# A change to a kernel

A Trainium2 kernel in Tile. Each change is traced through the code before it is run; then its result is given, and at the end why.

## The inputs

From the reference program:

~~~python
D_MODEL = 1024
BATCH = 1
SEQ = 256
DEPTH = 1
SSD_EXPAND = 2
SSD_D_INNER = SSD_EXPAND * D_MODEL
SSD_HEAD_DIM = 64
SSD_N_HEADS = SSD_D_INNER // SSD_HEAD_DIM
SSD_N_GROUPS = 4
SSD_HEADS_PER_GROUP = SSD_N_HEADS // SSD_N_GROUPS
SSD_D_STATE = 128
SSD_CONV_WIDTH = 4
SSD_CONV_DIM = SSD_D_INNER + 2 * SSD_N_GROUPS * SSD_D_STATE
DT_MIN = 0.001
DT_MAX = 0.1
A_MIN = 1.0
A_MAX = 16.0
RET_N_HEADS = 8
RET_QK_HEAD_DIM = D_MODEL // RET_N_HEADS
RET_V_HEAD_DIM = 2 * RET_QK_HEAD_DIM
RET_QK_DIM = RET_N_HEADS * RET_QK_HEAD_DIM
RET_V_DIM = RET_N_HEADS * RET_V_HEAD_DIM
ROPE_BASE = 10000.0
MAX_POS_OFFSET = 4096
CHUNK = 128
FFN_DIM = 2816
FFN_RESIDUAL_WEIGHT = 0.5
N_MOD = 9
EPS = 1e-6
MIX_IN_SIZES = (SSD_D_INNER, SSD_CONV_DIM, SSD_N_HEADS, RET_QK_DIM, RET_QK_DIM,
                RET_V_DIM, RET_V_DIM, D_MODEL, D_MODEL)
MIX_IN_DIM = sum(MIX_IN_SIZES)
kernel_name = "hybrid_ssd_retention_macaron_adaln"
~~~

The reference program's inputs, by name, type and shape:

~~~text
x: float32 [1, 256, 1024]
c: float32 [1, 1024]
positions: int32 [1, 256]
ada_w: float32 [1, 1024, 9216]
ada_b: float32 [1, 9216]
norm_ffn1_w: float32 [1, 1024]
ffn1_w_in: float32 [1, 1024, 5632]
ffn1_w_out: float32 [1, 2816, 1024]
norm_mix_w: float32 [1, 1024]
mix_w_in: float32 [1, 1024, 13344]
mix_gate_b: float32 [1, 2048]
ssd_conv_w: float32 [1, 4, 3072]
ssd_conv_b: float32 [1, 3072]
ssd_dt_bias: float32 [1, 32]
ssd_a_log: float32 [1, 32]
ssd_d: float32 [1, 32]
ssd_norm_w: float32 [1, 2048]
ret_norm_w: float32 [1, 2048]
w_br_ssd: float32 [1, 2048, 1024]
w_br_ret: float32 [1, 2048, 1024]
mix_w_out: float32 [1, 1024, 1024]
norm_ffn2_w: float32 [1, 1024]
ffn2_w_in: float32 [1, 1024, 5632]
ffn2_w_out: float32 [1, 2816, 1024]
norm_final_w: float32 [1024]
~~~

## The kernel

This version passes the check below. Parts that the changes do not touch are left out, as marked.

~~~python
import math
from contextlib import ExitStack
import numpy as np
import concourse.bacc as bacc
import concourse.bass as bass
import concourse.tile as tile
from concourse import mybir
from concourse._compat import with_exitstack
from concourse.bass_utils import run_bass_kernel_spmd
F32 = mybir.dt.float32
F32R = mybir.dt.float32r
I32 = mybir.dt.int32
AF = mybir.ActivationFunctionType
ALU = mybir.AluOpType
P = 128
T = 256
D = 1024
KD = D // P
FFN = 2816
NF = FFN // P
DI = 2048
NH = 32
EPS = 1e-6
N_MOD = 9
C_Z, C_XS, C_B, C_C, C_DT = 0, 2048, 4096, 4608, 5120
C_Q, C_K, C_V, C_G, C_GS, C_GR = 5152, 6176, 7200, 9248, 11296, 12320
MIX_IN = 13344
V_N1, V_N2, V_N3, V_AB = 0, 8, 16, 24
V_CW, V_CB = 96, 192
V_GB, V_SN, V_RN = 216, 232, 248
V_DS, V_DTB, V_AL = 264, 280, 312
N_VEC = 344
U_ROW = 320
HALVES_AT = {"still": (6, 1056), "alike": (48, 1072), "moved": (26, 1050),
            "first": (1072, 10)}
K_TRI, K_M = 0, 128
K_INV, K_SGN = 256, 257
N_CONST = 258
H_ID, H_N1, H_AB = KD * T, KD * T + P, KD * T + P + KD
N_HEAD = H_AB + 2 * KD
STAGE_BUFS = 4
HALF_BUFS = 4
SLOTS = 17
WIDE_BUFS = 5
F1 = 8
ORDER = (
# ... lines 47 to 56 left out
def constants():
    c = np.zeros((P, N_CONST), np.float32)
    i = np.arange(P)
    c[:, K_TRI:K_TRI + P] = i[:, None] <= i[None, :]
    c[:, K_M:K_M + P] = 1.0 / D
    c[:, K_INV] = 10000.0 ** (-(i % 64) / 64.0)
    c[:, K_SGN] = np.where(i < 64, -1.0, 1.0)
    lg = np.log1p(-np.exp2(-5.0 - np.arange(8)))
    rel = np.arange(T)[None, :] - i[:, None]
    dm = np.where(rel >= 0, np.exp(lg[:, None, None] * np.maximum(rel, 0)), 0.0) * P ** -0.5
    dm = np.ascontiguousarray(dm.transpose(1, 0, 2).reshape(P, 8 * T)).astype(np.float32)
    return c, dm
@with_exitstack
def layer(ctx: ExitStack, tc: tile.TileContext, a, out, packing):
    nc = tc.nc
    pe, act, dve = nc.tensor, nc.scalar, nc.vector
    cst = ctx.enter_context(tc.tile_pool(name="cst", bufs=1))
    wp = ctx.enter_context(tc.tile_pool(name="wp", bufs=1))
    sp = ctx.enter_context(tc.tile_pool(name="sp", bufs=1))
    dp = ctx.enter_context(tc.tile_pool(name="dp", bufs=1, space=bass.MemoryType.DRAM))
    pp = ctx.enter_context(tc.tile_pool(name="pp", bufs=4, space=bass.MemoryType.PSUM))
    pm = ctx.enter_context(tc.tile_pool(name="pm", bufs=4, space=bass.MemoryType.PSUM))
    for tag, n, bufs in (("am", KD, 2), ("g", KD, 2), ("eb", 4, 1), ("gap", 8, 1)):
        sp.tile([P, n], F32, tag=tag, name=tag, bufs=bufs)
    uid = [0]
    def nm(s):
        uid[0] += 1
        return f"{s}_{uid[0]}"
    def proj_ps():
        return pp.tile([P, 2, T], F32, tag="proj", name=nm("proj"))
    def misc_ps():
        return pm.tile([P, 512], F32, tag="misc", name=nm("misc"))
    def stage():
        return wp.tile([P, 2048], F32, tag="wst", name=nm("wst"), bufs=STAGE_BUFS)
    used = {}
    def fetch(st, w, lay):
        n, at_ = st.shape[1], used.get(w, 0)
        used[w] = at_ + P * n
        packing.append((w, at_, n, lay))
        nc.sync.dma_start(st, a[w][at_:at_ + P * n].rearrange("(p n) -> p n", p=P))
    def load(w, r0, nk, c0, ncol):
        st = stage()[:, :nk * ncol]
        fetch(st, w, lambda m: m[r0:r0 + nk * P, c0:c0 + ncol].reshape(nk, P, ncol)
              .transpose(1, 0, 2))
        return st.rearrange("p (k n) -> p k n", k=nk)
    def weight_halves(kind="still"):
        t = wp.tile([P, 2048 + 64], F32R, tag="wh", name=nm("wh"), bufs=HALF_BUFS)
        return tuple(t[:, at_:at_ + 1024] for at_ in HALVES_AT[kind])
    def half(v, kind="still"):
        nk, n = v.shape[1], v.shape[2]
        hi, lo = weight_halves(kind)
        hi = hi[:, :nk * n].rearrange("p (k n) -> p k n", k=nk)
        lo = lo[:, :nk * n].rearrange("p (k n) -> p k n", k=nk)
        act.copy(hi, v)
        dve.tensor_tensor(lo, v, hi.bitcast(F32), ALU.subtract)
        return hi, lo
    def split_into(hi, lo, src):
        cast = act.copy(hi, src).ins
        dve.tensor_tensor(lo, src, hi.bitcast(F32), ALU.subtract)
        return cast
    def mm3(o, l, r, first, last, skip=False, turned=False):
        if turned:
            pe.matmul(o, l[1], r[0], start=False, stop=False, skip_group_check=skip)
            pe.matmul(o, l[0], r[0], start=False, stop=False, skip_group_check=skip)
            pe.matmul(o, l[0], r[1], start=False, stop=False, skip_group_check=skip)
            return
        pe.matmul(o, l[0], r[0], start=first, stop=False, skip_group_check=skip)
        pe.matmul(o, l[0], r[1], start=False, stop=False, skip_group_check=skip)
        pe.matmul(o, l[1], r[0], start=False, stop=last, skip_group_check=skip)
    def at(pair, *idx):
        return pair[0][idx], pair[1][idx]
    def wide_at(u, kt):
        return u[2][:, kt, :], u[3][:, kt, :]
    al = slice(None)
    k = cst.tile([P, N_CONST], F32, name="k")
    head = cst.tile([P, N_HEAD], F32, name="head")
    h = head[:, :KD * T].rearrange("p (f t) -> p f t", f=KD)
    ident = head[:, H_ID:H_ID + P]
    triu = k[:, K_TRI:K_TRI + P]
    mean_m = k[:, K_M:K_M + P]
    ones = cst.tile([P, P], F32, name="ones")
    dve.memset(ones, 1.0)
    epsc = cst.tile([P, 1], F32, name="epsc")
    dve.memset(epsc, EPS)
    phase = {"load": None, "uses": []}
    def table(name):
        ins = act.preload_act_table_set(name).ins
        for u_ in phase["uses"]:
            tc.add_manual_dep(ins, u_.name, mybir.DependencyInfo(
                mybir.DependencyClass.NoSync, mybir.DependencyReason.DATA), reason="table order")
        phase.update(load=ins, uses=[])
    def lookup(*args, **kw):
        with tc.issue_after(phase["load"]):
            phase["uses"].append(act.activation(*args, **kw).ins)
    col = cst.tile([P, N_VEC], F32, name="col")
    cb = cst.tile([P, D], F32, name="cb")
    raw = cst.tile([P, N_MOD, KD], F32, name="raw")
    modc = cst.tile([P, N_MOD, KD], F32, name="modc")
    rope_c = cst.tile([P, T], F32, name="ropec")
    rope_s = cst.tile([P, T], F32, name="ropes")
    def ada_dots(st, j, f0):
        for i in range(st.shape[1]):
            dve.scalar_tensor_tensor(st[:, i, :], st[:, i, :], 1.0, cb, ALU.mult, ALU.mult,
                                     accum_out=raw[:, j, f0 + i:f0 + i + 1])
    def ada_rows(st, j, f0):
        n = st.shape[1] // D
        fetch(st, "ada_w", lambda m: m[:, j * D + f0 * P:j * D + (f0 + n) * P].T
              .reshape(n, P, D).transpose(1, 0, 2))
        return st.rearrange("p (f k) -> p f k", f=n)
    ada_room = [stage]
    def ada_piece(j, k2):
        ada_dots(ada_rows(ada_room[0](), j, 2 * k2), j, 2 * k2)
        if k2 == KD // 2 - 1:
            dve.tensor_tensor(modc[:, j, :], raw[:, j, :],
                              col[:, V_AB + j * KD:V_AB + (j + 1) * KD], ALU.add)
    ada_todo = [(j, k2) for j in (2, 4, 3, 5, 7, 6, 8) for k2 in range(KD // 2)]
    def ada_next(*which):
        if ada_todo and (not which or ada_todo[0][0] in which):
            ada_piece(*ada_todo.pop(0))
    def rstd(parts, mean):
        ps = misc_ps()
        for i, s in enumerate(parts):
            pe.matmul(ps[:, :T], mean, s, start=i == 0, stop=i == len(parts) - 1)
        rs = sp.tile([P, T], F32, tag="rs", name=nm("rs"), bufs=2)
        t = sp.tile([P, T], F32, tag="rt", name=nm("rt"), bufs=2)
        lookup(rs, ps[:, :T], AF.Ln, bias=epsc)
        lookup(rs, rs, AF.Exp, scale=-0.5)
        dve.tensor_tensor(t, rs, rs, ALU.mult)
        dve.scalar_tensor_tensor(t, ps[:, :T], EPS, t, ALU.add, ALU.mult)
# ... lines 186 to 188 left out
    def new_u():
        full = [sp.tile([P, KD, U_ROW], F32R, tag=n, name=nm(n), bufs=1) for n in ("uh", "ul")]
        return tuple(t[:, :, :T] for t in full) + tuple(t[:, :, :T + 2] for t in full)
    def u_tile(u, f, t, jsh):
        sh = modc[:, jsh, f:f + 1]
        act.activation(u[0][:, f, :], t, AF.Identity, bias=sh)
        dve.scalar_tensor_tensor(u[1][:, f, :], t, sh, u[0][:, f, :].bitcast(F32),
                                 ALU.add, ALU.subtract)
    sums = []
    def square_add(f):
        if f == 0:
            sums[:] = [sp.tile([P, T], F32, tag="ssum", name=nm("ssum"), bufs=1)]
            act.activation(sums[0], h[:, f, :], AF.Square)
            return
        sq = sp.tile([P, T], F32, tag="sq", name=nm("sq"), bufs=2)
        act.activation(sq, h[:, f, :], AF.Square)
        if f < KD - 1:
            dve.tensor_tensor(sums[0], sums[0], sq, ALU.add)
        else:
            sums.append(sq)
    def scale_col(vn, jsc):
        am = sp.tile([P, KD], F32, tag="am", name=nm("am"), bufs=2)
        dve.scalar_tensor_tensor(am, modc[:, jsc, :], 1.0, col[:, vn:vn + KD], ALU.add, ALU.mult)
        return am
    ready = []
    def modulated(ha, u, jsh, w, cols, at_kt=1, c_next=None):
        rs = []
        ps = early_project(w, cols, u, at_kt, lambda: rs.append(rstd(sums, mean_m)))
# ... lines 217 to 226 left out
        b = sp.tile([P, 4], F32, tag="eb", name=nm("eb"), bufs=1)
# ... lines 228 to 231 left out
    def early_project(w, cols, u, at_kt, between):
        sts = [load(w, 0, KD, c0, 256) for c0 in cols]
        ps = [proj_ps().rearrange("p f t -> p (f t)") for _ in range(2)]
        ps += [misc_ps() for _ in range(2)]
        for kh in range(2):
            hv = [half(st[:, 4 * kh:4 * kh + 4, :]) for st in sts]
            for kk in range(4):
                kt = 4 * kh + kk
# ... lines 240 to 243 left out
                        mm3(ps[2 * i + f][:, :T + 2], at(hv[i], al, kk, slice(f * P, (f + 1) * P)),
                            wide_at(u, kt), kt == 0, kt == KD - 1)
        return ps
    def pair_halves(w, c0):
        st = load(w, 0, KD, c0, 256)
        return [half(st[:, :, f * P:(f + 1) * P]) for f in range(2)]
    def pair_project(w, c0, u, ready=None):
        st = None if ready else load(w, 0, KD, c0, 256)
        ps = proj_ps()
        for f in range(2):
            hv = ready[f] if ready else half(st[:, :, f * P:(f + 1) * P])
            for kt in range(KD):
                mm3(ps[:, f, :], at(hv, al, kt), at(u, al, kt), kt == 0, kt == KD - 1,
                    turned=kt == 4)
        return ps
    def swiglu(fp, pg, pu, ah, alo, f0):
        n = pg.shape[1]
        s = fp.tile([P, 2, T], F32, tag="s", name=nm("s"), bufs=2)[:, :n, :]
        lookup(s, pg, AF.Silu)
        dve.tensor_tensor(s, s, pu, ALU.mult)
        split_into(ah[:, f0:f0 + n, :], alo[:, f0:f0 + n, :], s)
    def residual(jg, factor, am, ha, u, jsh):
        g = sp.tile([P, KD], F32, tag="g", name=nm("g"), bufs=2)
        dve.tensor_scalar(g, modc[:, jg, :], factor, None, ALU.mult)
        def shift():
            split_into(u[2][:, :, T:], u[3][:, :, T:],
                       modc[:, jsh, :].unsqueeze(2).broadcast_to([P, KD, 2]))
        def done(f, ps):
            if f == KD - 2:
                shift()
            dve.scalar_tensor_tensor(h[:, f, :], ps, g[:, f:f + 1], h[:, f, :], ALU.mult, ALU.add)
            square_add(f)
            act.activation(ha(f), h[:, f, :], AF.Copy, scale=am[:, f:f + 1])
            act.activation(u[0][:, f, :], h[:, f, :], AF.Copy, scale=am[:, f:f + 1])
            dve.tensor_tensor(u[1][:, f, :], ha(f), u[0][:, f, :].bitcast(F32), ALU.subtract)
        return done
    def contract(w, nk, acts, done, each=lambda: None):
        for f2 in range(KD // 2):
            ps = [proj_ps(), proj_ps()]
            for k0 in range(0, nk, 8):
                kn = min(8, nk - k0)
                st = load(w, k0 * P, kn, f2 * 256, 256)
                for f in range(2):
                    hv = half(st[:, :, f * P:(f + 1) * P])
                    for kt in range(kn):
                        mm3(ps[f][:, 0, :], at(hv, al, kt), acts(k0 + kt),
                            k0 + kt == 0, k0 + kt == nk - 1, turned=kt == 4)
                    if k0 + kn == nk:
                        done(f2 * 2 + f, ps[f][:, 0, :])
                each()
    w1 = "ffn1_w_in"
    with (tc.tile_pool(name="ep", bufs=1) as ep,
          tc.manual_schedule(engines={e.engine for e in (pe, act, dve, nc.sync)})):
        table("silu_and_others")
        crow = ep.tile([1, D], F32, name="crow")
        act.dma_start(crow, a["c"])
        for c0, c1 in ((0, 4 * T), (4 * T, N_HEAD)):
            nc.sync.dma_start(head[:, c0:c1], a["head"][:, c0:c1])
        def ada01(kt):
            st = ep.tile([P, 2 * D], F32, tag="ada", name=nm("ada"), bufs=4)
            return [ada_rows(st[:, i * D:(i + 1) * D], 1 - i, kt) for i in range(2)]
        def w01(kt):
            st = stage()
            parts = ((0,), (1,)) if kt == 0 else ((0, 1),)
            for js in parts:
                fetch(st[:, js[0] * F1 * P:(js[-1] + 1) * F1 * P], w1, lambda m, js=js: np.stack(
                    [m[kt * P:(kt + 1) * P, j * FFN:j * FFN + F1 * P] for j in js], axis=1))
            return st.rearrange("p (j n) -> p j n", j=2)
        def warm(n):
            ps = misc_ps()
            for i in range(n):
                pe.matmul(ps[:, :P], ones, ones, start=True, stop=True)
        sts, wst = [], []
        for kt in range(3):
            sts.append(ada01(kt))
            wst.append(w01(kt))
        mean1 = ep.tile([P, 1], F32, name="mean1")
        dve.memset(mean1, 1.0 / D)
        bn1 = ep.tile([P, KD], F32, name="bn1")
        cps, stat = [misc_ps() for _ in range(2)], misc_ps()
        for q in range(2):
            pe.matmul(cps[q], ones[0:1, :], crow[:, q * 512:(q + 1) * 512], start=True, stop=True)
        for i in range(2):
            sq = ep.tile([P, 4, T], F32, tag="sq2", name=nm("sq2"), bufs=2)
            act.activation(sq, h[:, 4 * i:4 * i + 4, :], AF.Square)
            lookup(cb[:, i * 512:(i + 1) * 512], cps[i], AF.Silu)
            dve.tensor_tensor(sq[:, 0:2, :], sq[:, 0:2, :], sq[:, 2:4, :], ALU.add)
            dve.tensor_tensor(sq[:, 0, :], sq[:, 0, :], sq[:, 1, :], ALU.add)
            for tt in range(2):
                pe.matmul(stat[:, tt:tt + 1], sq[:, 0, tt * P:(tt + 1) * P], mean1,
                          start=i == tt == 0, stop=i == tt == 1, skip_group_check=True)
        warm(3)
        u = new_u()
        am = sp.tile([P, KD], F32, tag="am", name=nm("am"), bufs=2)
        def halves(kt):
            return tuple(zip(*[weight_halves() for _ in range(2)]))
        def highs(kt, hw, j):
            act.copy(hw[0][j], wst[kt][:, j, :])
        def lows(kt, hw, j):
            dve.tensor_tensor(hw[1][j], wst[kt][:, j, :], hw[0][j].bitcast(F32), ALU.subtract)
        def scale_col1(kt):
            act.activation(am[:, kt:kt + 1], raw[:, 1, kt:kt + 1], AF.Identity,
                           bias=bn1[:, kt:kt + 1], scale=head[:, H_N1 + kt:H_N1 + kt + 1])
        def shift_col1(kt):
            act.activation(modc[:, 0, kt:kt + 1], raw[:, 0, kt:kt + 1], AF.Identity,
                           bias=head[:, H_AB + kt:H_AB + kt + 1])
        def normed(kt, rb):
            xn = ep.tile([P, T], F32, tag="xn", name=nm("xn"), bufs=2)
            dve.scalar_tensor_tensor(xn, h[:, kt, :], am[:, kt:kt + 1], rb, ALU.mult, ALU.mult)
            return xn
        def u_high(kt, xn):
            act.activation(u[0][:, kt, :], xn, AF.Identity, bias=modc[:, 0, kt:kt + 1])
        def u_low(kt, xn):
            dve.scalar_tensor_tensor(u[1][:, kt, :], xn, modc[:, 0, kt:kt + 1],
                                     u[0][:, kt, :].bitcast(F32), ALU.add, ALU.subtract)
        def first_mms(kt, hw):
            tiles = [(j, f) for j in range(2) for f in range(F1)]
            if kt == KD - 1:
                tiles.sort(key=lambda jf: jf[1] // 2)
            if kt < 2:
                for w, x in ((0, 0), (0, 1), (1, 0)):
                    for j, f in tiles:
                        pe.matmul(banks[f // 2][j][:, f % 2, :], hw[w][j][:, f * P:(f + 1) * P],
                                  u[x][:, kt, :], start=kt == w == x == f % 2 == 0, stop=False,
                                  skip_group_check=True)
                return
            for j, f in tiles:
                mm3(banks[f // 2][j][:, f % 2, :], at((hw[0][j], hw[1][j]), al, slice(f * P, (f + 1) * P)),
                    at(u, al, kt), False, kt == KD - 1 and f % 2 == 1, skip=True,
                    turned=kt < KD - 1 and f == 4)
        ada_dots(sts[0][0], 1, 0)
        dve.scalar_tensor_tensor(bn1, head[:, H_AB + KD:H_AB + 2 * KD], 1.0,
                                 head[:, H_N1:H_N1 + KD], ALU.add, ALU.mult)
        r = ep.tile([P, 2], F32, name="r2")
        table("sqrt_and_others")
        lookup(r, stat[:, :2], AF.Sqrt, bias=epsc)
        hw = halves(0)
        scale_col1(0)
        highs(0, hw, 0)
        dve.reciprocal(r, r)
        dg = ep.tile([P, 2, P], F32, name="dg")
        dve.tensor_tensor(dg, ident.unsqueeze(1).broadcast_to([P, 2, P]),
                          r.unsqueeze(2).broadcast_to([P, 2, P]), ALU.mult)
        ps = misc_ps()
        pe.matmul(ps[:, :T], ones, dg.rearrange("p c t -> p (c t)"), start=True, stop=True)
        warm(3)
        ada_dots(sts[0][1], 0, 0)
        rb = ep.tile([P, T], F32, name="rb")
        xn = normed(0, ps[:, :T])
        shift_col1(0)
        u_high(0, xn)
        highs(0, hw, 1)
        act.copy(rb, ps[:, :T])
        table("silu_and_others")
        lows(0, hw, 0)
        u_low(0, xn)
        lows(0, hw, 1)
        banks = [[pool() for _ in range(2)] for pool in (proj_ps, proj_ps)]
        banks += [[misc_ps().rearrange("p (f t) -> p f t", f=2) for _ in range(2)] for _ in range(2)]
        for kt in range(KD):
            if kt + 3 < KD:
                sts.append(ada01(kt + 3))
                wst.append(w01(kt + 3))
            if kt + 1 < KD:
                hw_next = halves(kt + 1)
                ada_dots(sts[kt + 1][0], 1, kt + 1)
                scale_col1(kt + 1)
                highs(kt + 1, hw_next, 0)
                ada_dots(sts[kt + 1][1], 0, kt + 1)
                xn = normed(kt + 1, rb)
                shift_col1(kt + 1)
                u_high(kt + 1, xn)
                highs(kt + 1, hw_next, 1)
                lows(kt + 1, hw_next, 0)
                u_low(kt + 1, xn)
                lows(kt + 1, hw_next, 1)
            first_mms(kt, hw)
            hw = hw_next
    with tc.tile_pool(name=nm("fp"), bufs=1, reuse_waits="tile") as fp:
        ah = fp.tile([P, NF, T], F32R, name=nm("ah"))
        alo = fp.tile([P, NF, T], F32R, name=nm("al"))
        nT = fp.tile([P, KD, T], F32, name="nT")
        ada_room[0] = lambda: fp.tile([P, 2 * D], F32, tag="ada", name=nm("ada"), bufs=3)
        with tc.manual_schedule(engines={act.engine, dve.engine}):
            ready[:] = pair_halves(w1, F1 * P)
            for p2 in range(3):
                swiglu(fp, banks[p2][0], banks[p2][1], ah, alo, 2 * p2)
        swiglu(fp, banks[3][0], banks[3][1], ah, alo, 6)
        nc.sync.dma_start(col, a["vecs"])
        nc.sync.dma_start(k, a["consts"])
        for p2 in range(4, NF // 2):
            f0 = 2 * p2
            pg = pair_project(w1, f0 * P, u, ready if p2 == 4 else None)
            pu = pair_project(w1, FFN + f0 * P, u)
            swiglu(fp, pg, pu, ah, alo, f0)
            ada_next(2, 4)
            if p2 == 8:
                posi = fp.tile([P, T], I32, name="posi")
                nc.sync.dma_start(posi, a["positions"].broadcast_to([P, T]))
                wk = fp.tile([P, 3, T], F32, name="wk")
                ang, rn, rr = wk[:, 0, :], wk[:, 1, :], wk[:, 2, :]
                dve.tensor_copy(ang, posi)
                dve.tensor_scalar(ang, ang, k[:, K_INV:K_INV + 1], None, ALU.mult)
                c1 = 6.28125
                c2 = float(np.float32(math.floor((2 * math.pi - c1) * 2 ** 20) / 2 ** 20))
                c3 = float(np.float32(2 * math.pi - c1 - c2))
                magic = 1.5 * 2 ** 23
                hpi = float(np.float32(math.pi / 2))
                pi_lo = 3.1415925
                for dst, quarter in ((rope_s, 0.0), (rope_c, 0.25)):
# ... lines 454 to 461 left out
                    dve.tensor_scalar(rr, rr, pi_lo, -pi_lo, ALU.min, ALU.max)
                    lookup(dst, rr, AF.Sin)
                dve.tensor_scalar(rope_s, rope_s, k[:, K_SGN:K_SGN + 1], None, ALU.mult)
        table("natural_log_exp_and_others")
# ... lines 466 to 472 left out
    with tc.tile_pool(name="mx", bufs=1, reuse_waits="tile") as mx:
        def slot(shape, dt=F32, name="s"):
            return mx.tile(shape, dt, tag="slot", name=nm(name), bufs=SLOTS)
        def slot2():
            return slot([P, 4, T], F32R), slot([P, 4, T], F32R)
        def small(shape, tag, bufs=1):
            return mx.tile(shape, F32, tag=tag, name=nm(tag), bufs=bufs)
        def wide(shape, dt=F32):
            return mx.tile(shape, dt, tag="m", name=nm("m"), bufs=WIDE_BUFS)
# ... lines 482 to 485 left out
        rows = dp.tile([2, NH, P], F32, name="rows")
        def conv_pair(f0, dst):
            ps = pair_project(w_in, C_XS + f0 * P, u)
            t = mx.tile([P, 2, T], F32, tag="cv", name=nm("cv"), bufs=2)
            for f in range(2):
                def wc(tap):
                    i = V_CW + tap * 24 + f0 + f
                    return col[:, i:i + 1]
                act.activation(t[:, f, :], ps[:, f, :], AF.Identity,
                               bias=col[:, V_CB + f0 + f:V_CB + f0 + f + 1], scale=wc(3))
                for sh in (1, 2, 3):
                    dve.scalar_tensor_tensor(t[:, f, sh:], ps[:, f, :T - sh], wc(3 - sh),
                                             t[:, f, sh:], ALU.mult, ALU.add)
            lookup(dst, t, AF.Silu)
        table_of = {"e": "natural_log_exp_and_others", "s": "silu_and_others",
                    "g": "sigmoid_and_others"}
        now = ["e"]
        def need(t):
            if now[0] != t:
                now[0] = t
                table(table_of[t])
        dt, av = small([P, 2, NH], "dt"), small([P, 2, NH], "av")
        x2 = [2, NH]
        def dt_tile():
# ... lines 510 to 522 left out
            both, ahead = work[:2 * NH, 10], work[:, 11]
            dve.tensor_tensor(both, ident[:2 * NH, :NH], ident[:2 * NH, NH:2 * NH], ALU.add)
            dtr = wide([2 * NH, T])
            act.copy(dtr, ps[:2 * NH, 0, :])
            ps = misc_ps()
            for c in range(2):
                pe.matmul(ps[:, c * NH:(c + 1) * NH], dtr[:, c * P:(c + 1) * P], both,
                          start=True, stop=True)
            v, e, s1, s2, pl = (work[:, 2 * i:2 * i + 2] for i in range(5))
            dve.tensor_tensor(v, ps[:, :64].rearrange("p (c h) -> p c h", c=2),
                              dtb.unsqueeze(1).broadcast_to([P] + x2), ALU.add)
            act.activation(e, v, AF.Abs)
            lookup(ahead, col[:, V_AL:V_AL + NH], AF.Exp)
            lookup(e, e, AF.Exp, scale=-1.0)
            dve.tensor_scalar(s1, e, 2.0, None, ALU.add)
            dve.reciprocal(s1, s1)
            dve.tensor_tensor(s1, s1, e, ALU.mult)
            dve.tensor_tensor(s2, s1, s1, ALU.mult)
# ... lines 541 to 545 left out
            dve.scalar_tensor_tensor(dt, pl, 2.0, v, ALU.mult, ALU.add)
            dve.scalar_tensor_tensor(av, dt, -1.0, ahead.unsqueeze(1).broadcast_to([P] + x2),
                                     ALU.mult, ALU.mult)
        xs, zs = {}, {}
        def conv(p2):
            need("s")
            if p2 < 8:
                if p2 % 2 == 0:
                    xs[p2 // 2] = slot([P, 4, T])
                dst = xs[p2 // 2]
            else:
                dst = bT if p2 < 10 else cT
            conv_pair(2 * p2, dst[:, p2 % 2 * 2:p2 % 2 * 2 + 2, :])
        def silu_half(key, c0, p2):
            need("s")
            if p2 == 0:
                zs[key] = slot([P, 4, T])
            if key == ("z", 0):
                for f in range(4):
                    lookup(zs[key][:, f, :], first[f][0], AF.Silu, bias=first[f][1])
                return
            ps = pair_project(w_in, c0 + p2 * 256, u)
            lookup(zs[key][:, 2 * p2:2 * p2 + 2, :], ps, AF.Silu)
        bn = small([P, 512], "bn").rearrange("p (g n) -> p g n", g=4)
        cs, dend = small([P, 2, NH], "cs"), small([P, NH], "dend")
        cbs, states, masks = [], {}, {}
        def bc_products():
            ps = misc_ps()
            for g in range(4):
                pe.transpose(ps[:, g * P:(g + 1) * P], bT[:, g, :P], ident)
            act.copy(bn, ps.rearrange("p (g n) -> p g n", g=4))
            cbm = slot([P, 4, 2, P])
            for g2 in range(2):
                ps = misc_ps()
                for gg in range(2):
                    for c in range(2):
                        g = g2 * 2 + gg
                        pe.matmul(ps[:, (gg * 2 + c) * P:(gg * 2 + c + 1) * P],
                                  bT[:, g, c * P:(c + 1) * P], cT[:, g, c * P:(c + 1) * P],
                                  start=True, stop=True)
                dve.tensor_tensor(cbm[:, g2 * 2:g2 * 2 + 2].rearrange("p g c l -> p (g c) l"),
                                  ps.rearrange("p (a l) -> p a l", a=4),
                                  triu.unsqueeze(1).broadcast_to([P, 4, P]), ALU.mult)
            cbs.append(cbm)
        def decays():
            need("e")
            ps = misc_ps()
            for c in range(2):
                pe.matmul(ps[:, c * NH:(c + 1) * NH], triu, av[:, c, :], start=True, stop=True)
            dve.tensor_copy(cs, ps[:, :64].rearrange("p (c h) -> p c h", c=2))
            ps = misc_ps()
            pe.matmul(ps[:, :NH], ones, av[:, 0, :], start=True, stop=True)
            dve.tensor_tensor(dend, ps[:, :NH], cs[:, 0, :], ALU.subtract)
            lookup(dend, dend, AF.Exp)
            ps = misc_ps()
            for c in range(2):
                pe.matmul(ps[:NH, c * P:(c + 1) * P], av[:, c, :], triu, start=True, stop=True)
            rw = wide([NH, T])
            dve.tensor_copy(rw, ps[:NH, :T])
            nc.gpsimd.dma_start(rows.rearrange("c h l -> h c l"),
                                rw.rearrange("h (c l) -> h c l", c=2))
        def ssd_states(g):
            xd = slot([P, 2, 512])
            for c in range(2):
                ps = misc_ps()
                for f in range(4):
                    pe.transpose(ps[:, f * P:(f + 1) * P], xs[g][:, f, c * P:(c + 1) * P], ident)
                dve.tensor_tensor(
                    xd[:, c, :].rearrange("p (h q) -> p h q", h=8),
                    ps.rearrange("p (h q) -> p h q", h=8),
                    dt[:, c, 8 * g:8 * g + 8].unsqueeze(2).broadcast_to([P, 8, 64]), ALU.mult)
            xe = small([P, 512], "xe")
            dve.tensor_tensor(
                xe.rearrange("p (h q) -> p h q", h=8), xd[:, 0, :].rearrange("p (h q) -> p h q", h=8),
                dend[:, 8 * g:8 * g + 8].unsqueeze(2).broadcast_to([P, 8, 64]), ALU.mult)
            states[g] = xd, xe
        def ssd_state(g):
            xd, xe = states[g]
            st = small([P, 512], "st")
            ps = misc_ps()
            pe.matmul(ps, bn[:, g, :], xe, start=True, stop=True)
            act.copy(st, ps)
            states[g] = xd, st
        def mask_rows(g):
            ec = small([P, 512], "ec", 2)
            m = [wide([P, 8, P]) for _ in range(2)]
            masks[g] = ec, m
            for c in range(2):
                nc.gpsimd.dma_start(m[c], rows[c:c + 1, 8 * g:8 * g + 8, :].broadcast_to([P, 8, P]))
            for hh in range(2):
                src = rows[1:2, 8 * g:8 * g + 8, :].rearrange("o (i two) l -> two o i l", two=2)[hh]
                nc.gpsimd.dma_start(ec[hh * 64:hh * 64 + 64, :].rearrange("p (i l) -> p i l", i=4),
                                    src.broadcast_to([64, 4, P]))
        def ssd_masks(g, c):
            need("e")
            ec, m = masks[g]
            for hl in range(8):
                hd = 8 * g + hl
                act.activation(m[c][:, hl, :], m[c][:, hl, :], AF.Relu,
                               bias=cs[:, c, hd:hd + 1], scale=-1.0)
            lookup(m[c], m[c], AF.Exp, scale=-1.0)
            if c == 1:
                lookup(ec, ec, AF.Exp)
        def mask_scores(g):
            for c in range(2):
                dve.tensor_tensor(masks[g][1][c], masks[g][1][c],
                                  cbs[0][:, g, c, :].unsqueeze(1).broadcast_to([P, 8, P]), ALU.mult)
        def ssd_back(g):
            (xd, st), (ec, m) = states.pop(g), masks.pop(g)
            for f2 in range(2):
                py = misc_ps()
                for f in range(2):
                    for hh in range(2):
                        hl = (f2 * 2 + f) * 2 + hh
                        for c in range(2):
                            pe.matmul(py[hh * 64:hh * 64 + 64, f * T + c * P:f * T + (c + 1) * P],
                                      xd[:, c, hl * 64:hl * 64 + 64], m[c][:, hl, :],
                                      start=True, stop=True)
                for f in range(2):
                    ff = f2 * 2 + f
                    i = 4 * g + ff
                    dve.scalar_tensor_tensor(xs[g][:, ff, :], xs[g][:, ff, :], dskip[:, i:i + 1],
                                             py[:, f * T:(f + 1) * T], ALU.mult, ALU.add)
            po = misc_ps()
            for f in range(4):
                pe.matmul(po[:, f * P:(f + 1) * P], st[:, f * P:(f + 1) * P], cT[:, g, P:],
                          start=True, stop=True)
            dve.tensor_tensor(ec, ec, po, ALU.mult)
            dve.tensor_tensor(xs[g][:, :, P:], xs[g][:, :, P:],
                              ec.rearrange("p (f l) -> p f l", f=4), ALU.add)
        hls, halves = {}, {}
        ones_r = mx.tile([P, P], F32R, tag="onesr", name="onesr", bufs=1)
        act.copy(ones_r, ones)
        def mean_halves(n, s):
            hi, lo = (mx.tile([P, T], F32R, tag=t, name=nm(t), bufs=1) for t in ("sqh", "sql"))
            cast = act.activation(hi, s, AF.Copy, scale=1.0 / n).ins
            dve.scalar_tensor_tensor(lo, s, 1.0 / n, hi.bitcast(F32), ALU.mult, ALU.subtract)
            return (hi, lo), cast
        def norm_a(g):
            y, sz = xs[g], zs["z", g]
            dve.tensor_tensor(y, y, sz, ALU.mult)
            act.activation(sz, y, AF.Square)
            dve.tensor_tensor(sz[:, 0:2, :], sz[:, 0:2, :], sz[:, 2:4, :], ALU.add)
            dve.tensor_tensor(sz[:, 0, :], sz[:, 0, :], sz[:, 1, :], ALU.add)
            halves["s", g], _ = mean_halves(512, sz[:, 0, :])
        def norm_b(g):
            need("e")
            y = xs.pop(g)
            zs.pop(("z", g))
            rs = rstd(halves.pop(("s", g)), ones_r)
            for f in range(4):
                i = V_SN + 4 * g + f
                dve.scalar_tensor_tensor(y[:, f, :], y[:, f, :], col[:, i:i + 1], rs,
                                         ALU.mult, ALU.mult)
            hl = slot2()
            split_into(hl[0], hl[1], y)
            hls["s", g] = hl
# ... lines 703 to 722 left out
        def gate_tile(n, c0, vb, p2, func):
            if p2 == 0:
                gates[n] = [slot([P, 4, T]) for _ in range(2)]
            ps = pair_project(w_in, c0 + p2 * 256, u)
            if func == AF.Sigmoid:
                need("g")
            for f in range(2):
                i = p2 * 2 + f
                (lookup if func == AF.Sigmoid else act.activation)(
                    gates[n][i // 4][:, i % 4, :], ps[:, f, :], func,
                    bias=col[:, vb + i:vb + i + 1])
        def gate_ssd():
            need("g")
            for q in range(2):
                lookup(gates["s"][q], gates["s"][q], AF.Sigmoid)
                dve.tensor_tensor(totals["s"][q], totals["s"][q], gates["s"][q], ALU.mult)
        vn, v_ps = [], []
# ... lines 740 to 754 left out
        def rotary(c0, dst):
            ps = pair_project(w_in, c0, u)
            t = mx.tile([P, 2, T], F32, tag="cv", name=nm("rt"), bufs=2)
            for lo_, hi_ in ((0, 64), (64, 0)):
                act.copy(t[lo_:lo_ + 64], ps[hi_:hi_ + 64])
            dve.tensor_tensor(t, t, rope_s.unsqueeze(1).broadcast_to([P, 2, T]), ALU.mult)
            dve.tensor_tensor(dst, ps, rope_c.unsqueeze(1).broadcast_to([P, 2, T]), ALU.mult)
            dve.tensor_tensor(dst, dst, t, ALU.add)
        qk = {}
        def rope_pair(n, c0, g):
            if g % 2 == 0:
                qk[n, g // 2] = slot([P, 4, T])
            rotary(c0 + g * 256, qk[n, g // 2][:, (g % 2) * 2:(g % 2) * 2 + 2, :])
        dms, scs, pys = {}, {}, {}
        def ret_scores(hd):
# ... lines 770 to 774 left out
            q, kk = qk["q", hd // 4][:, hd % 4, :], qk["k", hd // 4][:, hd % 4, :]
            ps = misc_ps()
            pe.matmul(ps[:, :T], kk[:, :P], q, start=True, stop=True)
            pe.matmul(ps[:, T:T + P], kk[:, P:], q[:, P:], start=True, stop=True)
            sc = wide([P, T + P])
            dve.tensor_tensor(sc[:, :T], ps[:, :T], dmask[:, hd % 2, :], ALU.mult)
            dve.tensor_tensor(sc[:, T:], ps[:, T:T + P], dmask[:, hd % 2, :P], ALU.mult)
            scs[hd] = sc
        def ret_values(hd):
            sc, v = scs.pop(hd), vn[hd // 2][:, hd % 2]
            py = misc_ps().rearrange("p (e t) -> p e t", e=2)
            for eh in range(2):
                es = slice(eh * P, (eh + 1) * P)
                pe.matmul(py[:, eh, :], v[:, 0, es], sc[:, :T], start=True, stop=False)
                pe.matmul(py[:, eh, P:], v[:, 1, es], sc[:, T:], start=False, stop=True)
            sq = mx.tile([P, 2, T], F32, tag="cv", name=nm("rsq"), bufs=2)
            act.activation(sq, py, AF.Square)
            dve.tensor_tensor(sq[:, 0, :], sq[:, 0, :], sq[:, 1, :], ALU.add)
            hl, cast = mean_halves(256, sq[:, 0, :])
            if hd == 0:
                phase["uses"].append(cast)
# ... lines 796 to 843 left out
        def ha(f):
            return hA[f // 4][:, f % 4, :]
# ... lines 846 to 850 left out
    with tc.tile_pool(name=nm("fp"), bufs=1, reuse_waits="tile") as fp:
        ah, alo = (fp.tile([P, NF * T + n], F32R, name=nm(name))[:, n:]
                   .rearrange("p (f t) -> p f t", f=NF) for name, n in (("ah", 0), ("al", 26)))
        w1 = "ffn2_w_in"
        hN = fp.tile([P, 2, D], F32, name="hN")
        gb = fp.tile([P, D], F32, name="gb")
        wf = fp.tile([P, D], F32, name="wf")
        for p2 in range(NF // 2):
            if p2 == 0:
                s = fp.tile([P, 2, T], F32, tag="s", name=nm("s"), bufs=2)
                for f in range(2):
                    lookup(s[:, f, :], first[f][0], AF.Silu, bias=first[f][1])
                    dve.scalar_tensor_tensor(s[:, f, :], first[2 + f][0], first[2 + f][1],
                                             s[:, f, :], ALU.add, ALU.mult)
# ... lines 865 to 870 left out
            if p2 == 1:
                nc.sync.dma_start(wf, a["norm_final_w"].broadcast_to([P, D]))
            if p2 == 5:
                g = sp.tile([P, KD], F32, tag="g", name=nm("g"), bufs=2)
                dve.tensor_scalar(g, modc[:, 8, :], 0.5, None, ALU.mult)
                diag = fp.tile([P, KD, P], F32, tag="diag", name="diag")
                dve.tensor_tensor(diag, ident.unsqueeze(1).broadcast_to([P, KD, P]),
                                  g.unsqueeze(2).broadcast_to([P, KD, P]), ALU.mult)
                for q in range(2):
                    ps = misc_ps()
                    pe.matmul(ps, ones, diag[:, 4 * q:4 * q + 4, :].rearrange("p f t -> p (f t)"),
                              start=True, stop=True)
                    act.copy(gb[:, q * 512:(q + 1) * 512], ps)
            if p2 == 6:
                for tt in range(2):
                    for q in range(2):
                        ps = misc_ps()
                        for f in range(4):
                            pe.transpose(ps[:, f * P:(f + 1) * P],
                                         h[:, q * 4 + f, tt * P:(tt + 1) * P], ident)
                        act.copy(hN[:, tt, q * 512:(q + 1) * 512], ps)
        table("sqrt_and_others")
        blocks = ((0, 512), (512, 256), (768, 256))
        ss = fp.tile([P, 2, 4], F32, name="ss6")
        for bi, (c0, n) in enumerate(blocks):
            final = bi == len(blocks) - 1
            cs_ = slice(c0, c0 + n)
            ps = [proj_ps().rearrange("p f t -> p (f t)")[:, :n] for _ in range(2)]
            per = 2048 // n
            for k0 in range(0, NF, per):
                kn = min(per, NF - k0)
                st = load("ffn2_w_out", k0 * P, kn, c0, n)
                hvs = [half(st[:, k2:min(k2 + per // 2, kn), :],
                            "moved" if n == 256 else "first") for k2 in range(0, kn, per // 2)]
                order = [(kk, tt) for kk in range(kn) for tt in range(2)]
                if final and k0 + kn == NF:
                    order = [(kk, tt) for tt in range(2) for kk in range(kn)]
                for kk, tt in order:
                    kt, ts = k0 + kk, slice(tt * P, (tt + 1) * P)
                    mm3(ps[tt], (ah[:, kt, ts], alo[:, kt, ts]),
                        at(hvs[kk // (per // 2)], al, kk % (per // 2)), kt == 0, kt == NF - 1)
            for tt in range(2):
                t = fp.tile([P, 512], F32, tag="t", name=nm("t"), bufs=2)[:, :n]
                o = hN[:, tt, cs_]
                dve.tensor_tensor(t, ps[tt], gb[:, cs_], ALU.mult)
                dve.tensor_tensor(t, o, t, ALU.add)
                q = fp.tile([P, 512], F32, tag="q", name=nm("q"), bufs=1)[:, :n]
                act.activation(q, t, AF.Square, accum_out=ss[:, tt, bi:bi + 1])
                dve.tensor_tensor(o, t, wf[:, cs_], ALU.mult)
                if bi == 1:
                    s3 = ss[:, tt, 3:4]
                    dve.tensor_tensor(s3, ss[:, tt, 0:1], ss[:, tt, 1:2], ALU.add)
                    dve.tensor_scalar(s3, s3, 1.0 / D, EPS, ALU.mult, ALU.add)
                if final:
                    r = ss[:, tt, 2:3]
                    lookup(r, r, AF.Sqrt, bias=ss[:, tt, 3:4], scale=1.0 / D)
                    dve.reciprocal(r, r)
                    rows = slice(tt * P, (tt + 1) * P)
                    lo_, up = hN[:, tt, :512], hN[:, tt, 512:]
                    if tt == 0:
                        act.activation(hN[:, 0, :], hN[:, 0, :], AF.Copy, scale=r)
                        nc.sync.dma_start(out[rows, :], hN[:, 0, :])
                    else:
                        dve.tensor_scalar(up, up, r, None, ALU.mult)
                        nc.sync.dma_start(out[rows, 512:], up)
                        act.activation(lo_, lo_, AF.Copy, scale=r)
                        act.dma_start(out[rows, :512], lo_)
_SHAPES = {
    "positions": (1, T), "ada_w": (D, N_MOD * D), "ffn1_w_in": (D, 2 * FFN),
    "ffn1_w_out": (FFN, D), "mix_w_in": (D, MIX_IN), "w_br_ssd": (DI, D), "w_br_ret": (DI, D),
    "mix_w_out": (D, D), "ffn2_w_in": (D, 2 * FFN), "ffn2_w_out": (FFN, D),
    "norm_final_w": (1, D), "c": (1, D),
}
_BLOCKED = ("ada_w", "ffn1_w_in", "ffn1_w_out", "mix_w_in", "w_br_ssd", "w_br_ret", "mix_w_out",
            "ffn2_w_in", "ffn2_w_out")
_VECS = ("norm_ffn1_w", "norm_mix_w", "norm_ffn2_w", "ada_b", "ssd_conv_w", "ssd_conv_b",
         "mix_gate_b", "ssd_norm_w", "ret_norm_w")
def kernel(**inputs):
    nc = bacc.Bacc("TRN2", target_bir_lowering=False, num_devices=1,
                   dynamic_dma_scratch_size=8192)
    arrays, aps = {}, {}
    consts, dmask = constants()
    given = {n: np.ascontiguousarray(np.asarray(inputs[n]).reshape(s)) for n, s in _SHAPES.items()}
    vecs = [np.asarray(inputs[n]).reshape(-1, P) for n in _VECS]
    d = np.repeat(np.asarray(inputs["ssd_d"]).reshape(NH // 2, 2).T, 64, axis=0)
    rows = [np.broadcast_to(np.asarray(inputs[n]).reshape(1, NH), (P, NH))
            for n in ("ssd_dt_bias", "ssd_a_log")]
    given["vecs"] = np.ascontiguousarray(np.concatenate([np.concatenate(vecs).T, d, *rows], axis=1))
    given["consts"], given["dmask"] = consts, dmask
    x = np.asarray(inputs["x"]).reshape(T, KD, P).transpose(2, 1, 0).reshape(P, KD * T)
    given["head"] = np.ascontiguousarray(np.concatenate(
        [x, np.eye(P, dtype=np.float32), given["vecs"][:, V_N1:V_N1 + KD],
         given["vecs"][:, V_AB:V_AB + 2 * KD]], axis=1))
    for name, v in given.items():
        arrays[f"in_{name}_dram"] = v
        shape = (v.size,) if name in _BLOCKED else v.shape
        aps[name] = nc.dram_tensor(f"in_{name}_dram", shape, mybir.dt.from_np(v.dtype),
                                   kind="ExternalInput").ap()
    out = nc.dram_tensor("out_0_dram", (T, D), F32, kind="ExternalOutput").ap()
    with tile.TileContext(nc) as tc:
        packing = []
        layer(tc, aps, out, packing)
    for name in _BLOCKED:
        arrays[f"in_{name}_dram"] = np.concatenate(
            [np.ascontiguousarray(lay(given[name])).reshape(P * n)
             for w, at_, n, lay in packing if w == name])
        assert arrays[f"in_{name}_dram"].size == given[name].size
    r = run_bass_kernel_spmd(nc, [arrays], core_ids=[0])
    return r.results[0]["out_0_dram"].reshape(1, T, D)
~~~

## The check

Each version is built for the chip and then run in the instruction-level simulator with its race detector on. The run must end, and the outputs must be finite and agree with the reference within bounds. A version can fail by a data race, a semaphore race, a deadlock, NaN or inf, wrong values, a read of memory that it has not written, or a refusal by the build. The simulator fills memory that was never written with NaN and refuses most reads of bytes that still belong to an earlier tile. Tile gives a tile its slot at its first write; tiles of one tag take their slots in the order in which the code first writes them, while other ready work may be reordered; a deadlock over slots is found when the kernel is built. The race detector takes semaphore waits and drains, with what follows from them, as order. Queue order serves between TensorE's matmuls and transposes, except in the row-tile case below; on another engine it does not order a compute instruction's write after an earlier compute instruction's read, whatever the distance. It also counts as data races, when nothing orders them, two engines on one PSUM bank and 32-partition quadrant, reads included; two matmuls from different row tiles of one tiling mode into one bank and quadrant; and two Pool instructions in which different Q7 cores both read or both write the same 16 partitions, the cores being counted from each operand's start partition. A wait on an engine's compute instruction covers its earlier compute instructions. Most reads of SBUF or PSUM bytes last written under another tensor's name are refused, padding included.

## Change 1, to the kernel above

~~~diff
--- before.py
+++ after.py
@@ -295,8 +295,8 @@
     with (tc.tile_pool(name="ep", bufs=1) as ep,
           tc.manual_schedule(engines={e.engine for e in (pe, act, dve, nc.sync)})):
         table("silu_and_others")
-        crow = ep.tile([1, D], F32, name="crow")
-        act.dma_start(crow, a["c"])
+        crow = ep.tile([P, 256], F32, name="crow")
+        act.dma_start(crow.rearrange("(q r) n -> q r n", q=4)[:, 0, :], a["c"])
         for c0, c1 in ((0, 4 * T), (4 * T, N_HEAD)):
             nc.sync.dma_start(head[:, c0:c1], a["head"][:, c0:c1])
         def ada01(kt):
@@ -321,18 +321,28 @@
         dve.memset(mean1, 1.0 / D)
         bn1 = ep.tile([P, KD], F32, name="bn1")
         cps, stat = [misc_ps() for _ in range(2)], misc_ps()
-        for q in range(2):
-            pe.matmul(cps[q], ones[0:1, :], crow[:, q * 512:(q + 1) * 512], start=True, stop=True)
+        for q in range(4):
+            pe.matmul(cps[q // 2][:, q % 2 * 256:q % 2 * 256 + 256], ones[32 * q:32 * q + 1, :],
+                      crow[32 * q:32 * q + 1, :], start=True, stop=True)
+        warm(6)
         for i in range(2):
+            f0 = 4 * i
             sq = ep.tile([P, 4, T], F32, tag="sq2", name=nm("sq2"), bufs=2)
-            act.activation(sq, h[:, 4 * i:4 * i + 4, :], AF.Square)
-            lookup(cb[:, i * 512:(i + 1) * 512], cps[i], AF.Silu)
+            if i == 0:
+                lookup(cb[:, :512], cps[0], AF.Silu)
+                lookup(cb[:, 512:], cps[1], AF.Silu)
+            act.activation(sq[:, 0:2, :], h[:, f0:f0 + 2, :], AF.Square)
+            dve.tensor_tensor(sq[:, 2:4, :], h[:, f0 + 2:f0 + 4, :], h[:, f0 + 2:f0 + 4, :], ALU.mult)
             dve.tensor_tensor(sq[:, 0:2, :], sq[:, 0:2, :], sq[:, 2:4, :], ALU.add)
-            dve.tensor_tensor(sq[:, 0, :], sq[:, 0, :], sq[:, 1, :], ALU.add)
-            for tt in range(2):
-                pe.matmul(stat[:, tt:tt + 1], sq[:, 0, tt * P:(tt + 1) * P], mean1,
-                          start=i == tt == 0, stop=i == tt == 1, skip_group_check=True)
-        warm(3)
+            if i == 1:
+                dve.tensor_tensor(sq[:, 0, :], sq[:, 0, :], sq[:, 1, :], ALU.add)
+            for f in range(2 - i):
+                for tt in range(2):
+                    pe.matmul(stat[:, tt:tt + 1], sq[:, f, tt * P:(tt + 1) * P], mean1,
+                              start=i == f == tt == 0, stop=i == tt == 1, skip_group_check=True)
+            if i == 0:
+                warm(1)
+        warm(2)
         u = new_u()
         am = sp.tile([P, KD], F32, tag="am", name=nm("am"), bufs=2)
         def halves(kt):
@@ -379,20 +389,19 @@
         lookup(r, stat[:, :2], AF.Sqrt, bias=epsc)
         hw = halves(0)
         scale_col1(0)
+        dve.reciprocal(r, r)
+        ps = misc_ps()
+        for c in range(2):
+            pe.matmul(ps[:, c * P:(c + 1) * P], r[:, c:c + 1].broadcast_to([P, P]), ident,
+                      start=True, stop=True)
+        warm(4)
+        ada_dots(sts[0][1], 0, 0)
+        xn = normed(0, ps[:, :T])
         highs(0, hw, 0)
-        dve.reciprocal(r, r)
-        dg = ep.tile([P, 2, P], F32, name="dg")
-        dve.tensor_tensor(dg, ident.unsqueeze(1).broadcast_to([P, 2, P]),
-                          r.unsqueeze(2).broadcast_to([P, 2, P]), ALU.mult)
-        ps = misc_ps()
-        pe.matmul(ps[:, :T], ones, dg.rearrange("p c t -> p (c t)"), start=True, stop=True)
-        warm(3)
-        ada_dots(sts[0][1], 0, 0)
-        rb = ep.tile([P, T], F32, name="rb")
-        xn = normed(0, ps[:, :T])
         shift_col1(0)
         u_high(0, xn)
         highs(0, hw, 1)
+        rb = ep.tile([P, T], F32, name="rb")
         act.copy(rb, ps[:, :T])
         table("silu_and_others")
         lows(0, hw, 0)
@@ -939,7 +948,7 @@
     "positions": (1, T), "ada_w": (D, N_MOD * D), "ffn1_w_in": (D, 2 * FFN),
     "ffn1_w_out": (FFN, D), "mix_w_in": (D, MIX_IN), "w_br_ssd": (DI, D), "w_br_ret": (DI, D),
     "mix_w_out": (D, D), "ffn2_w_in": (D, 2 * FFN), "ffn2_w_out": (FFN, D),
-    "norm_final_w": (1, D), "c": (1, D),
+    "norm_final_w": (1, D), "c": (4, 256),
 }
 _BLOCKED = ("ada_w", "ffn1_w_in", "ffn1_w_out", "mix_w_in", "w_br_ssd", "w_br_ret", "mix_w_out",
             "ffn2_w_in", "ffn2_w_out")
~~~

### Trace

1. The diff, hunk by hunk.
- Hunk 1: `crow` goes from `[1, D]` to `[P, 256]` in pool `ep`; the ACT-queue DMA writes through `crow.rearrange("(q r) n -> q r n", q=4)[:, 0, :]`.
- Hunk 2a: two broadcast matmuls become four, operands at partitions `32*q`, outputs in column halves of `cps[0]` and `cps[1]` (pool `pm`, tag `misc`, 4 bufs); `warm(6)` is added.
- Hunk 2b: both Silu lookups move into `i == 0`; the squares are split between ACT and DVE; `stat` takes six matmuls; `warm(1)` and `warm(2)` replace `warm(3)`.
- Hunk 3: `dg` is removed; two matmuls with `r[:, c:c + 1].broadcast_to([P, P])` against `ident` fill `ps`; `warm(4)`; `highs(0, hw, 0)` moves after `normed`; the `rb` declaration moves.
- Hunk 4: input `c` is declared `(4, 256)`.

2. The DMA into `crow`. With q=4, r is 128/4 = 32, so the view `[:, 0, :]` has shape [4, 256] and names partitions 0, 32, 64, 96. The source `a["c"]` is [4, 256], 1024 elements, row q being `c[256q : 256q+256]`. Shapes agree. Does the partition step sit in a legal dim? The Trainium skill's "DMA: Bandwidth & Descriptors" warns that an SBUF pattern stepping partitions in a non-leading dim mis-addresses. Here the step of 32 partitions is in dim 0 and the last dim is contiguous, so that warning does not describe this pattern. On whether a leading step of 32 rows is accepted, the Trainium skill does not say; the point stays open as a possible build refusal.

3. Reads of `crow`. `crow[32 * q:32 * q + 1, :]` reads partitions 0, 32, 64, 96, exactly the four the DMA writes under that name. The other 124 partitions are never written and no printed line reads them. `ones[32 * q:32 * q + 1, :]` is covered by `dve.memset(ones, 1.0)` over all 128 partitions. No unwritten byte is read.

4. The four matmuls, by hand. Each has K = 1, M = 128, N = 256.
- q=0: operands at partition 0, output `cps[0][:, 0:256]`, bytes 0 to 1023 of the bank.
- q=1: operands at partition 32, output `cps[0][:, 256:512]`, bytes 1024 to 2047.
- q=2: operands at partition 64, output `cps[1][:, 0:256]`.
- q=3: operands at partition 96, output `cps[1][:, 256:512]`.
`misc_ps()` is `[P, 512]` fp32, 2048 bytes a partition, one whole bank. So q=0 and q=1 share one bank, and q=2 and q=3 share another, each on all four quadrants.

5. Values, taken apart from ordering. Column `q*256 + n` of the pair holds `c[256q + n]`, so `cb[:, :512]` and `cb[:, 512:]` get the same layout as before. `start=True` on q=1 clears the bank's written-bits but not the data of q=0, and nothing accumulates there later, so both halves survive.

6. Are q=0 and q=1 ordered? The Trainium skill's "TensorE: Matmul & The Clock Gate" states that the row tile follows the operands' start partition and that matmuls in distinct row groups run concurrently, starting a few nanoseconds apart. q=0 is row tile 0 and q=1 is row tile 32, both with K = 1 and M = 128, hence one tiling mode. The Trainium skill's "PSUM — Partial Sum Buffer" states that different row tiles cannot access one bank at the same time and that software must synchronise them; disjoint columns do not help. The check counts this very pair as a data race and denies queue order across row tiles. What could order them? They are adjacent in program order on TensorE. Their inputs, `crow` and `ones`, are waited on before q=0, and q=1 needs nothing newer. Their outputs are disjoint bytes of one tile, for which Tile gives two TensorE instructions queue order only. No wait, drain or manual dependency is written between them. The old code used `ones[0:1, :]` for both matmuls and a separate bank for each, so this pairing is new. The race is followed through: q=0 against q=1 in `cps[0]`, and again q=2 against q=3 in `cps[1]`. q=1 against q=2 is harmless, since two live tiles hold different banks.

7. Slots of tag `misc` (4 bufs), by first write. `cps[0]` takes slot 1, `cps[1]` slot 2, `warm(6)` slot 3, `stat` slot 4. `warm(6)` has no reader and is released after its matmuls. `warm(1)` and `warm(2)` need a free slot: the previous warm tile's, or those of `cps`, released after the two lookups, which depend only on the four matmuls and come earlier in program order. In hunk 3, `stat` is released after the Sqrt lookup; `ps` and `warm(4)` take two slots. The four `banks` tiles need `ps` released, after `act.copy(rb, ps[:, :T])`, which precedes them. No cycle forms.

8. The `stat` sum. i=0: `sq[:, 0:2]` holds h0², h1² from ACT, `sq[:, 2:4]` holds h2², h3² from DVE; the add leaves h0²+h2² and h1²+h3². `range(2)` gives four matmuls, `start` true only at f=0, tt=0. That one clears the bank's bits; (f=0, tt=1) overwrites column 1; f=1 accumulates on both columns. `warm(1)` in between writes another bank, since `stat` is live. i=1: both adds fold h4² to h7² into `sq[:, 0]`, and `range(1)` gives two accumulating matmuls, `stop` on the last. Each column ends with all eight squares over D, which is right. The DVE multiply has two SBUF inputs that both start at partition 0, and ACT and DVE write disjoint ranges of `sq`.

9. The broadcast of `r`. `out[m, n] = sum_k r[k, c] * ident[k, n] = r[n, c]`, so `ps[:, c*128 + n]` is the reciprocal root for token `c*128 + n` on every partition, as `ones` times `dg` gave. Both matmuls start at partition 0 with K = 128, one row tile, so queue order serves in the shared bank. They read `r` after `dve.reciprocal(r, r)`, a tracked cross-engine dependency that replaces the wait on `dg`. On a stationary fp32 operand with step 0, the Trainium skill does not say; this is a second open point for the build.

10. Moved lines. `normed(0, ps[:, :T])` on DVE and `act.copy(rb, ps[:, :T])` on ACT read one bank; `u_high(0, xn)` on ACT waits on `xn` and precedes the copy, which orders the two reads. `highs(0, hw, 0)` still precedes `lows(0, hw, 0)`. The lookups stay between `table("silu_and_others")` and `table("sqrt_and_others")`, and `ada_dots` reads `cb` after both. SBUF use falls: `crow` 4096 to 1024 bytes a partition, `dg` 1024 bytes gone.

11. Weighing. The values trace correctly and the slots do not lock. Two operands could be refused at build (steps 2 and 9), which would be met earlier, but no stated rule forbids either, so that fault is only possible. The row-tile pair of step 6 is present on every schedule and matches a case the race detector counts. The forecast is a data race, a PSUM bank conflict between the q=0 and q=1 matmuls into `cps[0]`.

Verdict before the run: it fails with a data race (chance of passing: 6 in 100).

### Result

The version failed with a data race.

~~~text
PsumBankConflict: PSUM bank conflict (core 0): PE WRITE(misc_7_117) and the earlier PE WRITE(misc_7_117) both use PSUM bank 4, partitions 0-31, and nothing orders them: the earlier instruction is PE instruction #1 and engine PE is only synchronized with PE instructions through #0. PSUM collision: two Tensor Engine matmuls from different row tiles (stationary operands at SBUF partitions 0 and 32, tiling mode 32x128) write the same PSUM bank quadrant (partitions 0-127 and 0-127) without ordering. The PE array runs different row tiles of one tiling mode concurrently; on trn2 this is NRT error 1004 (PSUM_COLLISION) at 4 or more fp32 columns per matmul and silently wrong sums at 1-2 columns.
Prior Instruction I-120 :  PE Matmult wait:S[DVE_49]>=1 out=[dt.float32@misc_7_117_set:[[512, 128], [1, 256]]] in=[dt.float32@crow_94_set:[[256, 1], [1, 256]], dt.float32@ones_78_set:[[128, 1], [1, 128]]] start_tensor_calc=True stop_tensor_calc=True tile_size=(32, 128) tile_position=(0, 0) 
Current Instruction I-121 :  PE Matmult out=[dt.float32@misc_7_117_set+256:[[512, 128], [1, 256]]] in=[dt.float32@crow_94_set+8192:[[256, 1], [1, 256]], dt.float32@ones_78_set+4096:[[128, 1], [1, 128]]] start_tensor_calc=True stop_tensor_calc=True tile_size=(32, 128) tile_position=(32, 0)  update:S[PE_49]+=2
~~~

## Trying a fix

Step 6 found this fault: I-120 is the q=0 matmul at tile position (0, 0), I-121 the q=1 matmul at (32, 0), and misc_7_117 is `cps[0]`. `cps[1]` repeats it for q=2 and q=3. Four row tiles need four banks, which tag `proj` has free here.

~~~diff
--- before.py
+++ after.py
@@ -321,7 +321,7 @@
         dve.memset(mean1, 1.0 / D)
         bn1 = ep.tile([P, KD], F32, name="bn1")
-        cps, stat = [misc_ps() for _ in range(2)], misc_ps()
+        cps, stat = [proj_ps() for _ in range(4)], misc_ps()
         for q in range(4):
-            pe.matmul(cps[q // 2][:, q % 2 * 256:q % 2 * 256 + 256], ones[32 * q:32 * q + 1, :],
+            pe.matmul(cps[q][:, 0, :], ones[32 * q:32 * q + 1, :],
                       crow[32 * q:32 * q + 1, :], start=True, stop=True)
         warm(6)
@@ -330,6 +330,6 @@
             sq = ep.tile([P, 4, T], F32, tag="sq2", name=nm("sq2"), bufs=2)
             if i == 0:
-                lookup(cb[:, :512], cps[0], AF.Silu)
-                lookup(cb[:, 512:], cps[1], AF.Silu)
+                for q in range(4):
+                    lookup(cb[:, q * 256:(q + 1) * 256], cps[q][:, 0, :], AF.Silu)
             act.activation(sq[:, 0:2, :], h[:, f0:f0 + 2, :], AF.Square)
             dve.tensor_tensor(sq[:, 2:4, :], h[:, f0 + 2:f0 + 4, :], h[:, f0 + 2:f0 + 4, :], ALU.mult)
~~~

Each row tile now writes its own bank. The four `proj` slots are unused until `banks`, whose writes wait for the four Silu lookups, earlier in program order, so no slot cycle forms. `misc` needs fewer slots than before. `cb` keeps its layout. The remaining risk is a fault the first message hid, chiefly around the step-0 stationary operand of the `r` matmuls or the reordered ACT and DVE work; a pass is likely. Chance of passing: 88 in 100.

The patched version passed the check.

The run confirms the patch in build and simulator; it was not run on a chip. It cures the fault: row tiles 0, 32, 64 and 96 write separate banks, and all four broadcast matmuls stay. Two Silu lookups become four. "Four row tiles need four banks" holds only while they are unordered. "`misc` needs fewer slots" fits this stretch alone: `banks[2]` and `banks[3]` still take all four.

## Why change 1 failed

The rule that decides stands in the message and in the Trainium skill's "PSUM — Partial Sum Buffer": different row tiles of one tiling mode must not write one bank and quadrant unordered, whatever the columns. The earlier kernel was protected twice: `ones[0:1, :]` kept both matmuls on one row tile, and each had its own bank. A chip would be harmed: that page reports error 1004 at four or more fp32 columns, and these matmuls write 256 (not run on a chip).

The trace in hindsight. The forecast was right. Step 6 decided it, on the bank count of step 4. The message names the pair in `cps[0]` only; the second pair, in `cps[1]`, is gone from the patched version too. Both open doubts are settled for the build and the simulator: the leading step of 32 partitions in the `crow` DMA (step 2) and the step-0 stationary operand `r[:, c:c + 1].broadcast_to([P, P])` (step 9) remain in the patched version, which passed; on the chip they are not run. The deciding steps did not rest on left-out lines.

To carry over. When a change moves matmul operands to start partitions 32, 64 or 96, list the PSUM bank and the quadrants that each matmul writes: two unordered matmuls from different row tiles of one tiling mode must not write one bank and quadrant. Different PSUM tiles separate them; disjoint columns of one bank do not.
